# A change to a kernel

A Trainium2 kernel in raw Bass. Each change is traced through the code before it is run; then its result is given, and at the end why.

## The inputs

From the reference program:

~~~python
D_MODEL = 1024
BATCH = 1
SEQ = 512
DEPTH = 2
DEC_BATCH = 8
DEC_SEQ = 8
PAST_LEN = 256
PAGE_SIZE = 128
D_MIX = D_MODEL
D_A = D_MIX // 2
H_A = 8
DH_A = D_A // H_A
CHUNK = 128
D_B = D_MIX - D_A
H_B = 4
DV = D_B // H_B
DK = DV // 2
D_QK = H_B * 2 * DK
D_IN = 2 * D_A + 2 * D_QK + D_B
Q_BLOCK = 128
ATTN_SCALE = DK ** -0.5
NEG_INF = -1e30
N_GROUPS = 4
E_PER = 4
N_EXP = N_GROUPS * E_PER
TOP_K = 2
D_E = 256
EPS = 1e-6
kernel_name = "hymba_chunkmlp_diffattn_hmoe_step"
_drawn_inputs = setup_inputs
def setup_inputs(seed: int = 0) -> dict:
    key = jax.random.key(seed)
    ks = jax.random.split(key, 26)
    n_pages = PAST_LEN // PAGE_SIZE
    n_used = DEC_BATCH * n_pages
    n_pool = n_used + n_used // 4
    f = jnp.float32
    nrm = lambda k, shape, s: jax.random.normal(k, shape, f) * s
    gain = lambda k, shape: 1.0 + 0.02 * jax.random.normal(k, shape, f)
    page_table = jax.random.permutation(ks[4], n_pool)[:n_used].reshape(DEC_BATCH, n_pages).astype(jnp.int32)
    return {
        "x_prompt": nrm(ks[0], (BATCH, SEQ, D_MODEL), 1.0),
        "x_sample": nrm(ks[1], (DEC_BATCH, DEC_SEQ, D_MODEL), 1.0),
        "cache_k": nrm(ks[2], (DEPTH, n_pool, PAGE_SIZE, H_B, 2 * DK), 1.0),
        "cache_v": nrm(ks[3], (DEPTH, n_pool, PAGE_SIZE, H_B, DV), 1.0),
        "page_table": page_table,
        "norm1_g": gain(ks[5], (DEPTH, D_MODEL)),
        "w_in": nrm(ks[6], (DEPTH, D_MODEL, D_IN), D_MODEL ** -0.5),
        "a_vnorm_g": gain(ks[7], (DEPTH, D_A)),
        "a_ws": nrm(ks[8], (DEPTH, H_A, CHUNK, CHUNK), CHUNK ** -0.5),
        "a_bs": 1.0 + nrm(ks[9], (DEPTH, H_A, CHUNK), 0.02),
        "qn_g": gain(ks[10], (DEPTH, DK)),
        "kn_g": gain(ks[11], (DEPTH, DK)),
        "lam_q1": nrm(ks[12], (DEPTH, DK), 0.1),
        "lam_k1": nrm(ks[13], (DEPTH, DK), 0.1),
        "lam_q2": nrm(ks[14], (DEPTH, DK), 0.1),
        "lam_k2": nrm(ks[15], (DEPTH, DK), 0.1),
        "b_onorm_g": gain(ks[16], (DEPTH, DV)),
        "w_out": nrm(ks[17], (DEPTH, D_MIX, D_MODEL), D_MIX ** -0.5),
        "norm2_g": gain(ks[18], (DEPTH, D_MODEL)),
        "router_g": nrm(ks[19], (DEPTH, D_MODEL, N_GROUPS), D_MODEL ** -0.5),
        "router_e": nrm(ks[20], (DEPTH, D_MODEL, N_EXP), D_MODEL ** -0.5),
        "w_gate": nrm(ks[21], (DEPTH, N_EXP, D_MODEL, D_E), D_MODEL ** -0.5),
        "w_up": nrm(ks[22], (DEPTH, N_EXP, D_MODEL, D_E), D_MODEL ** -0.5),
        "w_down": nrm(ks[23], (DEPTH, N_EXP, D_E, D_MODEL), D_E ** -0.5),
    }
def setup_inputs(seed=0):
    import zlib
    import numpy as np
    out = dict(_drawn_inputs(seed))
    spreads = {}
    factors = {'a_vnorm_g': 8.108, 'a_bs': 9.624, 'b_onorm_g': 2.966, 'norm2_g': 4.162}
    for name, (base, spread) in spreads.items():
        noise = np.random.default_rng([zlib.crc32(name.encode()), seed]).standard_normal(out[name].shape)
        drawn = base * np.exp(spread * noise) if base else spread * noise
        out[name] = __import__('jax').numpy.asarray(drawn.astype(out[name].dtype))
    for name, factor in factors.items():
        out[name] = (out[name] * factor).astype(out[name].dtype)
    return out
~~~

## The kernel

This version passes the check below. Parts that the changes do not touch are left out, as marked.

~~~python
import math
from contextlib import ExitStack, contextmanager
import numpy as np
import concourse.bass as bass
from concourse import mybir
ALU = mybir.AluOpType
ACT = mybir.ActivationFunctionType
AX = mybir.AxisListType
F32 = mybir.dt.float32
BF16 = mybir.dt.bfloat16
P = 128
L = 2
D = 1024
KD = D // P
NT = 5
TP = 4
TOK = NT * P
PLACE = (0, 1, 2, 4, 3)
SEQ = (0, 1, 2, TP, TP - 1)
LOW, HIGH = slice(0, P // 2), slice(P // 2, P)
NB, NS = 8, 8
NROW = NB * NS
H = 4
DK, DV = 64, 128
# ... lines 25 to 27 left out
E, G, EG = 16, 4, 4
DE = 256
NR = G + E
EPS = 1e-6
SCALE = DK ** -0.5
W = 512
HALF = KD // 2
PIECE = HALF * W
RING = 6
N_IN = 10
N_OUT = 4
N_DENSE = N_IN + N_OUT
PER_EXPERT = 3
BUFFERS = RING + 4
W_LAYER = N_DENSE + E * PER_EXPERT
EXTRA = 12
PER_LAYER = W_LAYER + EXTRA * PER_EXPERT
SKIP = 65536.0
CREDIT = 8
# ... lines 47 to 54 left out
C_ID, C_CAUSAL, C_BATCH, C_SPREAD, C_FIRST = (slice(i * P, (i + 1) * P) for i in range(5))
# ... lines 56 to 58 left out
C_ROWS = slice(8 * P + 64, 8 * P + 64 + NT * 4)
# ... lines 60 to 65 left out
STILL = 3
CLASSES = [[0], [1], [2], [e for e in range(STILL, E) if e % EG != EG - 1], [e for e in range(E) if e % EG == EG - 1]]
FIRST_PLACE = [0, 1, 2, STILL, E - G]
SLOTS = [[(0, 0, 128)], [(1, 0, 128)], [(2, 0, 128)], [(3, 0, 128)], [(7, 0, 96), (3, P, 32)], [(4, 0, 128)], [(9, 0, 64), (10, 0, 64)], [(5, 0, 128)],
         [(6, 0, 128)], [(11, 0, 64), (15, 0, 64)], [(8, 0, 96), (12, P, 32)], [(12, 0, 128)], [(13, 0, 128)], [(14, 0, 128)]]
NSLOT = len(SLOTS)
# ... lines 72 to 78 left out
    def __init__(self, sem, name, totals, start=0, answers=None):
        self.sem, self.name, self.totals = sem, name, totals
# ... lines 81 to 87 left out
    def inc(self, *label, by=1):
        self.local += by
        self.where[(Count.layer, *label)] = (self.local, tuple(n for n, _, _ in Count.loops))
        return self.sem, by
# ... lines 92 to 98 left out
    def at(self, *label, less=0):
        local, names = (self.answers or self).where.get((Count.layer, *label), (1 + less, ()))
        return self.sem, self.value(local - less + (self.begin if self.answers else 0), names)
    def now(self, more=0):
        return self.value(self.local + more, [n for n, _, _ in Count.loops])
# ... lines 104 to 108 left out
def only_if(eng, cond, body, arrivals=(), uncounted=(), otherwise=None):
    before = {c: c.local for c in Count.every}
    with eng.If(cond):
        body()
    after = {c: c.local for c in Count.every}
# ... lines 114 to 127 left out
def extras(eng, n_extra, slot, done=None, otherwise=None, **moved):
    def pair(key, number, q):
        slot(key, 0, number, q)
        only_if(eng, n_extra > number + 1, lambda: slot(key, 1, number + 1, q), **moved)
    def others():
        with turns(eng, "extra") as q:
            only_if(eng, n_extra > q * 2 + 2, lambda: pair("x", q * 2 + 2, q), **moved)
    def first():
        pair("e", 0, 0)
        only_if(eng, n_extra > 2, others, **moved)
        if done:
            done()
    only_if(eng, n_extra > 0, first, otherwise=otherwise, **moved)
@contextmanager
def turns(eng, name):
    before = {c: c.local for c in Count.every}
# ... lines 144 to 151 left out
def program(nc, totals, d):
    Count.loops, Count.every, Count.layer = [], [], 0
    with ExitStack() as ctx:
        def sb(name, shape, dt=F32):
            return ctx.enter_context(nc.sbuf_tensor(name, shape, dt))
        def count(name, start=0, answers=None):
# ... lines 158 to 163 stand in the diff
        hT = hT_cols[:, :].rearrange("p (k t) -> p k t", k=KD)
        spare = ring[:, RING - 2:RING, :].rearrange("p a n -> p (a n)")
        e_sb = spare[:, 0:2048].rearrange("p (b m k) -> p b m k", b=2, m=2)
        aT = spare[:, 2048:3072].rearrange("p (b j k) -> p b j k", b=2, j=4)
        es = spare[:, 3072:3072 + 768].rearrange("p (b k) -> p b k", b=2)
        cat_cols = sb("cat", [P, KD * TOK])
# ... lines 170 to 179 left out
        par = sb("par", [P, NPAR])
        ws = sb("ws", [P, HA, P])
        g1_sb = sb("g1_sb", [P, L, KD])
# ... lines 183 to 188 stand in the diff
        oS = sb("oS", [P, W])
        fold = sb("fold", [P, 64])
        c32 = sb("c32", [P, NC32])
# ... lines 192 to 202 left out
        y_low, y_high = (cols[:, :].rearrange("p (t n) -> p t n", t=NT) for cols in (qk, cat_cols))
        y_sb = hn
        others = [kc[:, :, :, :].rearrange("p c h t -> p (c h t)"), vc[:, :, :, :].rearrange("p c g n -> p (c g n)"),
                  v[:, 0:TP, :].rearrange("p t n -> p (t n)"), kva[:, 0:TP, :].rearrange("p t n -> p (t n)")]
        first_rows = ws[:, :, :].rearrange("p h t -> p (h t)")
# ... lines 208 to 212 left out
        M = sb("M", [P, NT * E], BF16)
        placed = o_sb[:, 0, 0:400].rearrange("p (i n) -> p i n", i=5)
        gates = o_sb[:, 0, 400:480].rearrange("p (t e) -> p t e", t=NT)
        placed_by = o_sb[:, 1, 0:NT * E].rearrange("p (t n) -> p t n", t=NT)
        order_of = cat_cols[:, 256:512].rearrange("p (n e) -> p n e", n=E)
        moved = cat_cols[:, 3840:3840 + NT * (E - STILL) * E].rearrange("p (t n e) -> p t n e", t=NT, n=E - STILL)
# ... lines 219 to 224 stand in the diff
        half = sb("half", [P, 64])
        pages = sb("pages", [1, NB * PAGES], mybir.dt.int32)
        ps = ctx.enter_context(nc.psum_tensor("ps", [P, 8, 512], F32))
        stat = {}
        used = 0
# ... lines 230 to 236 stand in the diff
        ident, identb = c32[:, C_ID], c16[:, B_ID]
        FIRST = {"S0": 0, "J": 1, "T0": 2, "T1": 3, "S1": 4, "I": 5, "O": 6, "F": 7}
        full = {u: count(f"full_{u}") for u in FIRST}
        read = {u: count(f"read_{u}", 1, full[u]) for u in FIRST}
        def bank(u, k=0):
            return ps[:, FIRST[u] + k, :]
        landed = [count(f"landed_{s}") for s in range(BUFFERS)]
        piece_used = count("piece_used", CREDIT)
# ... lines 245 to 250 left out
        k_stored, va_stored, v_stored, stored = count("k_stored"), count("va_stored"), count("v_stored"), count("stored")
        act_s, dve_s, pool_s = count("act_s"), count("dve_s"), count("pool_s")
        dve_c, pool_c = count("dve_c"), count("pool_c")
        pool_passed = ctx.enter_context(nc.semaphore("pool_passed"))
        x_ready = count("x_ready", NT)
        h_stored, h_last = count("h_stored"), count("h_last")
        hs_in = [count(f"hs_in{b}") for b in range(2)]
        hs_used = [count(f"hs_used{b}", 1) for b in range(2)]
# ... lines 259 to 264 stand in the diff
        block = ctx.enter_context(nc.Block())
        GROUPS = [range(0, 1), range(1, 2), range(2, 3), range(3, 7), range(7, 11), range(11, NSLOT)]
        GROUPS += [range(E + 4 * i, E + 4 * i + 4) for i in range(EXTRA // 4)]
        EXTRA_AT = {"e": W_LAYER, "x": W_LAYER + 2 * PER_EXPERT}
        INDEX_AT = {1: 3, 3: 4, 5: 5, 7: 6, 9: 7, 11: 8}
# ... lines 270 to 275 stand in the diff
            return [(slice(P - sum(w for _, _, w in SLOTS[n][i:]), P - sum(w for _, _, w in SLOTS[n][i + 1:])), pos, first)
                    for i, (pos, first, _) in enumerate(SLOTS[n])]
# ... lines 278 to 295 left out
        PASSED = list(dict.fromkeys(where for _, where in USES))
        FREED = {where: [part for part in LOADS if LAST_USE[part] == where] for where in PASSED}
        GONE = [part for where in PASSED for part in FREED[where]]
# ... lines 299 to 301 left out
        holds = {}
        for j, part in enumerate(LOADS):
            holds[part] = STEADY[j] if j < BUFFERS else holds[GONE[j - BUFFERS]]
# ... lines 305 to 310 stand in the diff
                return N_DENSE + (i - N_DENSE - BUFFERS) + 1
            if earlier:
# ... lines 313 to 324 left out
        SAMPLE_OUT = "J"
# ... lines 326 to 339 left out
        def _(sp):
# ... lines 341 to 346 left out
            for l in layers():
                expert_at = {}
                for i in [*(AHEAD if l else range(RING)), *range(RING, W_LAYER)]:
# ... lines 350 to 369 left out
                    if i >= N_DENSE:
                        pos, part = LOADS[i - N_DENSE]
                        if pos >= STILL:
                            if pos not in expert_at:
                                if not expert_at:
                                    sp.wait_ge(*dve_s.at("order"))
                                expert_at[pos] = sp.value_load(order[0:1, pos:pos + 1], min_val=0, max_val=E - 1)
                            at = expert_at[pos] * PER_EXPERT + (l * W_LAYER + N_DENSE + part)
                        else:
# ... lines 379 to 384 stand in the diff
                    for j in range(PER_EXPERT):
                        i = EXTRA_AT[key] + b * PER_EXPERT + j
                        sp.wait_ge(piece_used.sem, l * PER_LAYER + q * (2 * PER_EXPERT) + (max(i - RING + 1, W_LAYER) + CREDIT))
# ... lines 388 to 399 stand in the diff
        @block.gpsimd
        def _(pool):
            nc.gpsimd.memset(half[:, :], -0.5).then_inc(*pool_c.inc("half"))
            pool.dma_start(pages[:, :], d["pages"]).then_inc(*pages_in.inc(by=16))
            def wait(sem, value):
                pool.wait_ge(sem, value)
                pool.sem_inc(pool_passed, 1)
            def rsqrt(dst, src, n, size, label, at=slice(0, P)):
                wait(pool_c.sem, pool_c.now())
                nc.gpsimd.tensor_scalar(stat["ms"][at, 0:n], src, 1.0 / size, EPS, ALU.mult, ALU.add).then_inc(*pool_c.inc())
                wait(pool_c.sem, pool_c.now())
                nc.gpsimd.tensor_tensor(dst, stat["ms"][at, 0:n], half[at, 0:n], ALU.pow).then_inc(*pool_c.inc(*label))
# ... lines 412 to 420 left out
            for l in layers():
# ... lines 422 to 429 left out
                for t in range(NT):
                    wait(*act_s.at("ss1", t))
                    rsqrt(stat["rs"][:, t:t + 1], stat["ss"][:, t:t + 1], 1, D, ("rs1", t))
                    if t == 2:
                        if l == 0:
                            par_load()
                        pool.dma_start(ws[:, :, :], d["ws"][bass.DynSlice(l, 1), :, :, :].rearrange("a p h t -> (a p) h t")).then_inc(*ws_in.inc("ws", by=16))
                if l == 0:
                    wait(*dve_s.at("blank"))
                    for t in range(NT):
                        pool.dma_start(y_rows[TOK + t * P:TOK + (t + 1) * P, :], blank).then_inc(*blank_out.inc(by=16))
                    wait(pages_in.sem, 16)
                    wait(blank_out.sem, blank_out.now())
                if l:
                    wait(piece_used.sem, l * PER_LAYER + CREDIT)
                for b in range(2):
                    keys_load(b, l)
                    values_load(b, l)
                for t in range(NT):
                    wait(*dve_s.at("ssk", t))
# ... lines 450 to 500 left out
                def gather(b, index, key, landed):
                    if key[0] in "ex":
                        wait(*hs_used[b].at("tr", *key))
                    else:
                        wait(*hs_used[b].at("tr", *(key if key[0] == "m" else ("m", last_slot(b))), less=int(key[0] == "m")))
                    pool.indirect_dma_start(hs[:, b, :], None, h_rows, bass.IndirectOffsetOnAxis(index, 0),
                                            bounds_check=TOK - 1, oob_is_err=False).then_inc(*landed.inc("hs", *key, by=16))
                def scatter(b, index, key, landed):
# ... lines 509 to 515 stand in the diff
                    wait(*dve_s.at("rows", min(g for g, es in enumerate(GROUPS) if m in es)))
# ... lines 517 to 525 stand in the diff
                        n_extra = pool.value_load(flags[0:1, 0:1], min_val=0, max_val=EXTRA)
                        def first_extra():
# ... lines 528 to 534 stand in the diff
                            return table[:, number + E + more:number + E + more + 1]
                        nc.gpsimd.tensor_copy(icur[:, b, c:c + 1], table[:, bass.DynSlice(number + (E + more), 1)]).then_inc(*pool_c.inc())
                        wait(pool_c.sem, pool_c.now())
# ... lines 538 to 550 stand in the diff
            pending = []
            def mm(out, lhsT, rhs, start=True, stop=True, inc=None, tr=False, loose=False):
                if tr:
                    ins = pe.transpose(out, lhsT, rhs)
                else:
                    ins = pe.matmul(out, lhsT, rhs, start=start, stop=stop, skip_group_check=loose)
# ... lines 557 to 998 left out
        def _(act):
# ... lines 1000 to 1011 left out
            for l in layers():
# ... lines 1013 to 1154 left out
                def act_turned(b, key):
                    act.wait_ge(*full["J"].at("actT", *key))
                    nc.scalar.copy(actT[:, b, :, :], bank("J")[:, 0:2 * P].rearrange("p (f t) -> p f t", f=2)).then_inc(*read["J"].inc("actT", *key))
# ... lines 1158 to 1169 stand in the diff
                    if 1 <= n < NSLOT:
                        act_turned((n - 1) % 2, ("m", n - 1))
                    if n < NSLOT:
# ... lines 1173 to 1179 stand in the diff
                            rows = NROW if t == TP else P
                            act.dma_start(y_low[0:rows, t, :], y_rows[TOK + PLACE[t] * P:TOK + PLACE[t] * P + rows, :]).then_inc(*early_in[t].inc("early", by=16))
# ... lines 1182 to 1185 left out
                n_extra = extra_slots(act, "act")
                def slot(key, b, number, q):
# ... lines 1188 to 1193 left out
                def high_load(t):
                    n = NROW if t == TP else P
                    act.dma_start(y_high[0:n, t, :], y_rows[PLACE[t] * P:PLACE[t] * P + n, :]).then_inc(*high_in[t].inc("high", by=16))
                def scattered_mains():
                    for b in range(2):
                        act.wait_ge(*y_out[b].at("y", "m", last_slot(b)))
# ... lines 1200 to 1205 stand in the diff
                            act.wait_ge(*dve_s.at("low", t))
                            act.dma_start(y_low[0:n, t, :], y_rows[TOK + PLACE[t] * P:TOK + PLACE[t] * P + n, :]).then_inc(*low_in[t].inc("low", by=16))
                        if t >= 2:
                            high_load(t - 2)
                def load_high():
# ... lines 1211 to 1217 stand in the diff
            def link(ins):
                ins.then_inc(*dve_c.inc())
                dve.wait_ge(dve_c.sem, dve_c.now())
            vec.memset(x[NROW:P, TP, :], 0.0)
            vec.memset(v[LOW, TP, :], 0.0)
            vec.memset(blank, 0.0).then_inc(*dve_s.inc("blank"))
            def constants():
# ... lines 1225 to 1227 left out
                rows = c32[:, C_ROWS].rearrange("p (t c) -> p t c", c=4)
# ... lines 1229 to 1247 left out
            for l in layers():
# ... lines 1249 to 1325 left out
                link(vec.scalar_tensor_tensor(stat["rowf"], c32[:, C_MAP1], neglam, c32[:, C_MAP0], ALU.mult, ALU.add))
# ... lines 1327 to 1378 left out
                        vec.tensor_tensor(groups(o, H, DV), groups(bank("O"), H, DV), wide(stat["r0"][:, 4 * (t % 2):4 * (t % 2) + 4], H, DV), ALU.mult
                                          ).then_inc(*read["O"].inc("o", t))
# ... lines 1381 to 1480 left out
                    vec.tensor_copy(lg[:, t, :], bank("O")[:, t * NR:(t + 1) * NR]).then_inc(*read["O"].inc("logits", t))
# ... lines 1482 to 1511 left out
                        ins = vec.scalar_tensor_tensor(R[:, at], bank("I")[:, at], 1.0, M[:, at], ALU.add, ALU.mult)
# ... lines 1513 to 1553 left out
                vec.tensor_reduce(work[:, 0:1], bank("I")[:, 0:3], AX.X, ALU.add).then_inc(*read["I"].inc("first"))
# ... lines 1555 to 1562 left out
                link(vec.scalar_tensor_tensor(R[:, mine], bank("I")[:, mine], 1.0, M[:, mine], ALU.add, ALU.mult))
                vec.tensor_tensor(first_hot, place[:, TP - 1, 0:1].to_broadcast([P, P]), iota[:, 0:P], ALU.is_equal).then_inc(*dve_s.inc("late_hot"))
                vec.tensor_copy(stat["cnt"], bank("I")[:, NT * E:(NT + 1) * E]).then_inc(*read["I"].inc("ranks", NT))
# ... lines 1566 to 1572 left out
                    link(vec.scalar_tensor_tensor(size, stat["cnt"], float(E), c32[:, C_TIE], ALU.mult, ALU.add))
# ... lines 1574 to 1582 left out
                def places_by_size():
# ... lines 1584 to 1589 left out
                    low = rows_of[:, :, STILL:E, 3]
                    link(vec.tensor_scalar(low, both, 1000.0, None, ALU.is_gt))
                    link(vec.scalar_tensor_tensor(placed_by[:, :, STILL:E], low, -1024.0, both, ALU.mult, ALU.add))
                def index(g):
                    dve.wait_ge(*full["I"].at("idx", g))
                    n = len(GROUPS[g])
                    cols = bank("I")[:, 0:4 * n].rearrange("p (s c) -> p s c", c=4)
# ... lines 1597 to 1602 stand in the diff
                    dve.wait_ge(*dve_s.at("idx", g))
                def main_group(g):
                    for s in GROUPS[g]:
                        for at, pos, first in shares(s):
                            ins = one_hot(s, at, placed_by[:, :, pos], first)
                    ins.then_inc(*dve_s.inc("onehot", g))
# ... lines 1609 to 1612 left out
                        link(vec.tensor_reduce(stat["vt"], work.rearrange("p (t e) -> p t e", t=NT), AX.X, ALU.add))
                        link(vec.scalar_tensor_tensor(work, work, 0.5, selB, ALU.is_gt, ALU.mult))
                        link(vec.tensor_reduce(stat["rank"][:, 0:NT], work.rearrange("p (t e) -> p t e", t=NT), AX.X, ALU.add))
                        link(vec.tensor_copy(rows_ofx[:, s - E, :, 3], stat["rank"][:, 0:NT]))
# ... lines 1617 to 1625 left out
                    link(vec.tensor_copy(stat["ex"].rearrange("p (t n) -> p t n", t=NT), lg[:, :, G:NR]))
                    link(vec.tensor_reduce(stat["gm"], lgg, AX.X, ALU.max))
                    link(vec.tensor_tensor(lgg, lgg, wide(stat["gm"], NT, G), ALU.subtract))
                    link(vec.tensor_reduce(stat["em"], ex, AX.X, ALU.max))
                    link(vec.tensor_tensor(ex, ex, wide(stat["em"], NT * G, EG), ALU.subtract))
                    vec.tensor_copy(lg[:, :, G:20], stat["ex"].rearrange("p (t n) -> p t n", t=NT)).then_inc(*dve_s.inc("lgsub"))
                def gate_values():
# ... lines 1633 to 1636 left out
                    link(vec.tensor_copy(stat["ex"].rearrange("p (t n) -> p t n", t=NT), lg[:, :, G:20]))
                    link(vec.tensor_tensor(stat["ex"], stat["ex"], M[:, :], ALU.mult))
                    link(vec.tensor_reduce(stat["es"], ex, AX.X, ALU.add))
                    link(vec.scalar_tensor_tensor(stat["es"], stat["goh"], -1.0, stat["es"], ALU.mult, ALU.add))
                    link(vec.tensor_scalar(stat["es"], stat["es"], 1.0, 1e-30, ALU.add, ALU.max))
                    link(vec.reciprocal(stat["em"], stat["es"]))
                    em = stat["em"].rearrange("p (t g) -> p t g", t=NT)
                    link(vec.tensor_tensor(em, em, wide(stat["gw"], NT, G), ALU.mult))
                    g80 = gates[:, :, :].rearrange("p t e -> p (t e)")
                    link(vec.tensor_tensor(groups(g80, NT * G, EG), ex, wide(stat["em"], NT * G, EG), ALU.mult))
                    for a, sel in enumerate((selA, selB)):
                        link(vec.tensor_tensor(work, g80, sel, ALU.mult))
                        link(vec.tensor_reduce(stat["gAB"][:, a * NT:(a + 1) * NT], work.rearrange("p (t e) -> p t e", t=NT), AX.X, ALU.add))
                def late_gates():
                    late, lower = stat["late"], stat["gAB"][:, NT:2 * NT]
                    link(vec.scalar_tensor_tensor(work, win, 0.5, selB, ALU.is_gt, ALU.mult))
# ... lines 1653 to 1658 stand in the diff
                    link(vec.tensor_tensor(caps, order_of.rearrange("p n e -> p e n"), across(c32[:, C_CAP], E, E), ALU.mult))
                    link(vec.tensor_reduce(cap, caps, AX.X, ALU.add))
                    link(vec.tensor_tensor(over, stat["cnt"], cap, ALU.subtract))
# ... lines 1662 to 1664 left out
                    pairs = cmpA.rearrange("p n j -> p (n j)")[:, 0:E * E].rearrange("p (a b) -> p a b", a=E)
                    link(vec.tensor_tensor(pairs, nov.unsqueeze(1).to_broadcast([P, E, E]), groups(c32[:, C_TRI], E, E), ALU.mult))
                    link(vec.tensor_reduce(ovb, pairs, AX.X, ALU.add))
                    link(vec.tensor_reduce(stat["vt"][:, 0:1], nov, AX.X, ALU.add))
                    vec.tensor_copy(flags[:, 0:1], stat["vt"][:, 0:1])
# ... lines 1670 to 1692 left out
                def add_rows(t, gate, rows, arrival):
                    n = NROW if t == TP else P
                    dve.wait_ge(*arrival)
                    return vec.scalar_tensor_tensor(x[0:n, t, :], rows[0:n, t, :], gate[0:n, :], x[0:n, t, :], ALU.mult, ALU.add)
                def add_low(t):
                    add_rows(t, stat["gAB"][:, NT + t:NT + t + 1], y_low, early_in[t].at("early")).then_inc(*dve_s.inc("low", t))
                    dve.wait_ge(*dve_s.at("low", t))
                def gated(b, key):
                    dve.wait_ge(*act_s.at("sil", *key))
                    vec.tensor_tensor(act_sb[:, b, :], sil[:, b, :], bank(f"S{b}")[:, DE:2 * DE], ALU.mult).then_inc(*read[f"S{b}"].inc("gu", *key))
                in_turned(0, ("m", 0), (0,))
# ... lines 1704 to 1711 left out
                for n in range(NSLOT):
# ... lines 1713 to 1721 left out
                        gate_values()
                    if n == 4:
# ... lines 1724 to 1748 stand in the diff
                        add_high(t)
                    if l + 1 < L:
                        Count.layer = l + 1
# ... lines 1752 to 1754 left out
                            turned(t - 1)
                        if t == NT:
# ... lines 1757 to 1763 stand in the diff
    def blocks(w):
        k, n = w.shape
# ... lines 1766 to 1768 left out
    for l in range(L):
        parts = w[l * W_LAYER:(l + 1) * W_LAYER]
        cols = blocks(w_in[l])
# ... lines 1772 to 1807 left out
    for i, es in enumerate(CLASSES):
# ... lines 1809 to 1815 left out
    rows = np.zeros((P, NT, 4))
# ... lines 1817 to 1827 left out
    row, key = np.arange(32), np.arange(64)
    for g in range(PAIRS):
        ok = (key[None, :] // NS == 2 * g + row[:, None] // (2 * NS)) & (key[None, :] % NS <= row[:, None] % NS)
        at = B_SAMPLE.start + g * P
# ... lines 1832 to 1847 left out
def kernel(**inputs):
# ... lines 1849 to 1852 left out
    for _ in range(2):
        nc = bacc.Bacc("TRN2", target_bir_lowering=False, num_devices=1)
# ... lines 1855 to 1860 stand in the diff
~~~

## The check

Each version is built for the chip and then run in the instruction-level simulator with its race detector on. The run must end, and the outputs must be finite and agree with the reference within bounds. A version can fail by a data race, a semaphore race, a deadlock, NaN or inf, wrong values, a read of memory that it has not written, or a refusal by the build. The simulator fills memory that was never written with NaN and refuses most reads of bytes that still belong to an earlier tile.

## Change 1, to the kernel above

~~~diff
--- before.py
+++ after.py
@@ -158,6 +158,8 @@
             return Count(ctx.enter_context(nc.semaphore(name)), name, totals, start, answers)
         h_rows = nc.dram_tensor("h_rows", [TOK, D], F32).ap()
         y_rows = nc.dram_tensor("y_rows", [2 * TOK, D], F32).ap()
+        x_rows = nc.dram_tensor("x_rows", [TOK, D], F32).ap()
+        g_rows = nc.dram_tensor("g_rows", [TOK, 2], F32).ap()
         x = sb("x", [P, NT, D])
         ring = sb("ring", [P, RING, PIECE])
         hT_cols = sb("hT", [P, KD * TOK])
@@ -183,6 +185,8 @@
         kc = sb("kc", [P, 2, H, PAGES * P])
         vc = sb("vc", [P, 2, PAGES, W])
         blank = vc[:, 0, :, :].rearrange("p g n -> p (g n)")
+        g_pair = sb("g_pair", [P, NT, 2])
+        g_slot = sb("g_slot", [P, 3, 2])
         sqj = sb("sqj", [P, 2, W])
         tmp = sb("tmp", [P, W])
         o_sb = sb("o_sb", [P, 2, W])
@@ -219,6 +223,7 @@
         order = sb("order", [P, E], mybir.dt.int32)
         igat = sb("igat", [P, E + EXTRA + 2], mybir.dt.uint32)
         isca = sb("isca", [P, E + EXTRA], mybir.dt.uint32)
+        ilow = sb("ilow", [P, 3], mybir.dt.uint32)
         ifirst = sb("ifirst", [P, 1], mybir.dt.uint32)
         icur = sb("icur", [P, 2, 2], mybir.dt.uint32)
         flags = sb("flags", [P, 16], mybir.dt.int32)
@@ -230,7 +235,7 @@
         for name, w in [("ss", NT), ("rs", NT), ("ssk", 8 * NT), ("rsk", 8 * NT), ("ssa", NT), ("rsa", NT),
                         ("sso", 4 * NT), ("rso", 4 * NT), ("mx", 8), ("nb", 8), ("sm", 16), ("co", 8), ("r0", 8),
                         ("mxs", 4), ("nbs", 4), ("sms", 4), ("lam", 4), ("gm", 5), ("gs", 5), ("gw", 5),
-                        ("rank", 100), ("goh", 20), ("em", 20), ("es", 20), ("ex", 80), ("ms", 8), ("rowf", 1), ("gAB", 10), ("cnt", 16), ("nov", 16), ("ovb", 16), ("vt", 5), ("size", 16), ("at", 16), ("cap", 16), ("late", 5), ("tab", 1)]:
+                        ("rank", 100), ("goh", 20), ("em", 20), ("es", 20), ("ex", 80), ("ms", 8), ("rowf", 1), ("gAB", 10), ("cnt", 16), ("nov", 16), ("ovb", 16), ("vt", 5), ("size", 16), ("at", 16), ("cap", 16), ("late", 5), ("tab", 1), ("done", 15), ("main", 5)]:
             stat[name] = st[:, used:used + w]
             used += w
         assert used <= 640
@@ -259,6 +264,10 @@
         y_out = [count(f"y_out{b}") for b in range(2)]
         hs_inx = [count(f"hs_inx{b}") for b in range(2)]
         y_outx = [count(f"y_outx{b}") for b in range(2)]
+        x_kept, g_kept, fin_out = count("x_kept"), count("g_kept"), count("fin_out")
+        stored_again = count("stored_again")
+        main_in, x_again = ([count(f"{n}_in{t}") for t in range(NT)] for n in ("main", "x_again"))
+        xg_in, gg_in, yg_in = ([count(f"{n}_in{i}") for i in range(3)] for n in ("xg", "gg", "yg"))
         early_in, low_in, high_in = ([count(f"{n}_in{t}") for t in range(NT)] for n in ("early", "low", "high"))
         id_in, blank_out = count("id_in"), count("blank_out")
         passed = {e: ctx.enter_context(nc.semaphore(f"passed_{e}")) for e in ("sp", "act", "dve", "pe")}
@@ -270,6 +279,8 @@
         PLACES_AT = {1: 3, 3: 4, 5: 5, 6: 6, 8: 7, 10: 8}
         LAST = [n for n, parts in enumerate(SLOTS) if parts[0][0] >= E - G][0]
         LOW_AT = {LAST + 1: (0, 1), LAST + 2: (2, 3, 4)}
+        FIN = tuple(range(LAST, NSLOT))
+        assert len(FIN) == 3 and all(len(SLOTS[n]) == 1 and SLOTS[n][0][1:] == (0, P) for n in FIN)
         def last_slot(b, below=NSLOT):
             return max(n for n in range(below) if n % 2 == b)
         def shares(n):
@@ -305,6 +316,15 @@
         SLOT = [*((i if i < N_IN else i + 2) % RING for i in range(N_DENSE)), *(holds[part] for part in LOADS), *(EXTRA_BUFFERS[j % RING] for j in range(EXTRA * PER_EXPERT))]
         def piece(i):
             return ring[:, SLOT[i], :] if SLOT[i] < RING else others[SLOT[i] - RING]
+        FIN_FREE = len(GONE) - 7
+        def freed_buffer(j):
+            c = holds[GONE[j]]
+            return ring[:, c, :] if c < RING else others[c - RING]
+        x_slot = dict(zip(FIN, (first_rows, sqj[:, :, :].rearrange("p a n -> p (a n)"), hT_cols[:, 4 * D:5 * D])))
+        y_last, yg_first = cat_cols[:, 2560:2560 + D], cat_cols[:, 2560 + D:2560 + 2 * D]
+        yg_slot = dict(zip(FIN, (yg_first, freed_buffer(FIN_FREE)[:, 0:D], freed_buffer(FIN_FREE)[:, D:2 * D])))
+        def y_main(t):
+            return freed_buffer(FIN_FREE - 3 + t // 2)[:, t % 2 * D:(t % 2 + 1) * D]
         def freed_before(i):
             earlier = [j for j in range(i) if SLOT[j] == SLOT[i]]
             if i >= N_DENSE and earlier and earlier[-1] >= N_DENSE:
@@ -379,6 +399,31 @@
                             at = l * W_LAYER + N_DENSE + pos * PER_EXPERT + part
                     sp.dma_start(piece(i), d["w"][bass.DynSlice(at, 1), :, :].rearrange("a p n -> (a p) n")
                                  ).then_inc(*landed[SLOT[i]].inc("w", i, by=16))
+                def last_rows():
+                    for t in range(NT):
+                        sp.dma_start(x_rows[PLACE[t] * P:(PLACE[t] + 1) * P, :], x[:, t, :]).then_inc(*x_kept.inc("x", by=16))
+                    sp.wait_ge(*dve_s.at("pairs"))
+                    for t in range(NT):
+                        sp.dma_start(g_rows[PLACE[t] * P:(PLACE[t] + 1) * P, :], g_pair[:, t, :]).then_inc(*g_kept.inc("g", by=16))
+                    for b in range(2):
+                        sp.wait_ge(*y_out[b].at("y", "m", last_slot(b, LAST)))
+                    for t in range(NT):
+                        sp.dma_start(y_low[:, t, :], y_rows[TOK + PLACE[t] * P:TOK + (PLACE[t] + 1) * P, :]).then_inc(*early_in[t].inc("early", by=16))
+                    sp.wait_ge(piece_used.sem, l * PER_LAYER + (N_DENSE + FIN_FREE + CREDIT))
+                    for t in range(NT):
+                        n = NROW if t == TP else P
+                        sp.dma_start(y_main(t)[0:n, :], y_rows[PLACE[t] * P:PLACE[t] * P + n, :]).then_inc(*main_in[t].inc("main", by=16))
+                    for t in range(NT):
+                        sp.wait_ge(*dve_s.at("sum", t))
+                        sp.dma_start(d["y"][PLACE[t] * P:(PLACE[t] + 1) * P, :], x[:, t, :]).then_inc(*stored.inc("main", by=16))
+                    sp.wait_ge(*fin_out.at("fin"))
+                def store_again():
+                    for t in range(NT):
+                        sp.wait_ge(x_ready.sem, L * NT + t + 1)
+                        sp.dma_start(d["y"][PLACE[t] * P:(PLACE[t] + 1) * P, :], x[:, t, :]).then_inc(*stored_again.inc("again", by=16))
+                    sp.wait_ge(*stored_again.at("again"))
+                if l == L - 1:
+                    last_rows()
                 n_extra = extra_slots(sp, "sp")
                 def load(key, b, number, q):
                     e = sp.value_load(flags[0:1, bass.DynSlice(number + 1, 1)] if key == "x" else flags[0:1, number + 1:number + 2], min_val=0, max_val=E - 1)
@@ -388,12 +433,8 @@
                         sp.dma_start(piece(i),
                                      d["w"][bass.DynSlice(l * W_LAYER + e * PER_EXPERT + (N_DENSE + j), 1), :, :].rearrange("a p n -> (a p) n")
                                      ).then_inc(*landed[SLOT[i]].inc("w", i, by=16))
-                extras(sp, n_extra, load, arrivals=landed)
-            for t in range(NT):
-                n = NROW if t == TP else P
-                sp.wait_ge(x_ready.sem, L * NT + t + 1)
-                sp.dma_start(d["ys"] if t == TP else d["yp"][t * P:(t + 1) * P, :], x[0:n, t, :]).then_inc(*stored.inc(by=16))
-            sp.wait_ge(stored.sem, stored.now())
+                extras(sp, n_extra, load, done=store_again if l == L - 1 else None, arrivals=landed, uncounted=[stored_again])
+            sp.wait_ge(*stored.at("main"))
             sp.wait_ge(*v_stored.at("v"))
             sp.wait_ge(*va_stored.at("va"))
             sp.wait_ge(*k_stored.at("k"))
@@ -509,7 +550,8 @@
                     for u in ("J", "I") if key == ("m", NSLOT - 1) else ("O",):
                         wait(*read[u].at("down", *key))
                     rows = y_rows[0:TOK, :] if key[0] == "m" and key[1] >= LAST else y_rows
-                    pool.indirect_dma_start(rows, bass.IndirectOffsetOnAxis(index, 0), y_sb[:, b, :], None,
+                    result = y_last if l == L - 1 and key == ("m", NSLOT - 1) else y_sb[:, b, :]
+                    pool.indirect_dma_start(rows, bass.IndirectOffsetOnAxis(index, 0), result, None,
                                             bounds_check=rows.shape[0] - 1, oob_is_err=False).then_inc(*landed.inc("y", *key, by=16))
                 wait(*h_last.at("h"))
                 def gather_main(m):
@@ -517,9 +559,35 @@
                     gather(m % 2, igat[:, m:m + 1], ("m", m), hs_in[m % 2])
                 for m in range(1, 3):
                     gather_main(m)
+                def final_rows():
+                    wait(*x_kept.at("x"))
+                    wait(*g_kept.at("g"))
+                    wait(*pool_c.at("g_slot"))
+                    for i, n in enumerate(FIN):
+                        for out, table, landed in ((x_slot[n], x_rows, xg_in[i]), (g_slot[:, i, :], g_rows, gg_in[i])):
+                            pool.indirect_dma_start(out, None, table, bass.IndirectOffsetOnAxis(igat[:, n:n + 1], 0),
+                                                    bounds_check=TOK - 1, oob_is_err=False).then_inc(*landed.inc("in", by=16))
+                def lower_rows():
+                    for b in range(2):
+                        wait(*y_out[b].at("y", "m", last_slot(b, LAST)))
+                    wait(*dve_s.at("idx", len(GROUPS) - 1))
+                    for i, n in enumerate(FIN):
+                        if i == 1:
+                            wait(piece_used.sem, l * PER_LAYER + (N_DENSE + FIN_FREE + 1 + CREDIT))
+                        pool.indirect_dma_start(yg_slot[n], None, y_rows, bass.IndirectOffsetOnAxis(ilow[:, i:i + 1], 0),
+                                                bounds_check=2 * TOK - 1, oob_is_err=False).then_inc(*yg_in[i].inc("in", by=16))
+                def final_out(n):
+                    wait(*dve_s.at("fin", n))
+                    wait(*stored.at("main"))
+                    pool.indirect_dma_start(d["y"], bass.IndirectOffsetOnAxis(igat[:, n:n + 1], 0), x_slot[n], None,
+                                            bounds_check=TOK - 1, oob_is_err=False).then_inc(*fin_out.inc("fin", by=16))
+                if l == L - 1:
+                    nc.gpsimd.memset(g_slot[:, :, :], 0.0).then_inc(*pool_c.inc("g_slot"))
                 for n in range(NSLOT):
                     if n + 3 < NSLOT:
                         gather_main(n + 3)
+                    if l == L - 1 and n == LAST - 1:
+                        final_rows()
                     if n == NSLOT - 2:
                         wait(*dve_s.at("flags"))
                         wait(*dve_s.at("idx", len(GROUPS) - 1))
@@ -528,7 +596,13 @@
                             gather(b, igat[:, E + b:E + b + 1], ("x0", b), hs_inx[b])
                         for b in (1, 0):
                             only_if(pool, n_extra > b, first_extra, uncounted=hs_inx)
-                    scatter(n % 2, isca[:, n:n + 1], ("m", n), y_out[n % 2])
+                    if l < L - 1 or n < LAST:
+                        scatter(n % 2, isca[:, n:n + 1], ("m", n), y_out[n % 2])
+                    if l == L - 1 and n == LAST - 1:
+                        lower_rows()
+                if l == L - 1:
+                    for n in FIN:
+                        final_out(n)
                 def move(key, b, number, q):
                     def rows_at(table, more, c):
                         if key == "e":
@@ -538,13 +612,16 @@
                         return icur[:, b, c:c + 1]
                     def next_in():
                         gather(b, rows_at(igat, 2, 0), (key, b), hs_inx[b])
+                    if l == L - 1 and (key, b) == ("e", 0):
+                        for n in FIN:
+                            scatter(n % 2, isca[:, n:n + 1], ("m", n), y_out[n % 2])
                     wait(*read["O"].at("down", key, b))
                     if (key, b) == ("e", 0):
                         for t in range(NT):
                             wait(*early_in[t].at("early"))
                     scatter(b, rows_at(isca, 0, 1), (key, b), y_outx[b])
                     only_if(pool, n_extra > number + 2, next_in, uncounted=hs_inx)
-                extras(pool, n_extra, move, uncounted=[*hs_inx, *y_outx])
+                extras(pool, n_extra, move, uncounted=[*hs_inx, *y_outx, *(y_out if l == L - 1 else [])])
         ATT = [(i, h) for i in range(TP) for h in range(H)]
         @block.tensor
         def _(pe):
@@ -1158,12 +1235,15 @@
                 def result(b, key, reused):
                     ends = key == ("m", NSLOT - 1)
                     act.wait_ge(*full["J" if ends else "O"].at("down", *key))
-                    if reused:
+                    if ends and l == L - 1:
+                        act.wait_ge(*dve_s.at("fin", NSLOT - 1))
+                    elif reused:
                         act.wait_ge(*y_out[b].at("y", "m", last_slot(b) if key[0] in "ex" else key[1] - 2))
                     if ends:
-                        nc.scalar.copy(y_sb[:, b, 0:W], bank("J")).then_inc(*read["J"].inc("down", *key))
+                        out = y_last if l == L - 1 else y_sb[:, b, :]
+                        nc.scalar.copy(out[:, 0:W], bank("J")).then_inc(*read["J"].inc("down", *key))
                         act.wait_ge(*full["I"].at("down", *key))
-                        nc.scalar.copy(y_sb[:, b, W:D], bank("I")).then_inc(*read["I"].inc("down", *key))
+                        nc.scalar.copy(out[:, W:D], bank("I")).then_inc(*read["I"].inc("down", *key))
                         return
                     nc.scalar.copy(y_sb[:, b, :], ps[:, 6:8, :].rearrange("p a n -> p (a n)")).then_inc(*read["O"].inc("down", *key))
                 for n in range(NSLOT + 1):
@@ -1173,7 +1253,7 @@
                         silu(n % 2, ("m", n))
                     if n == 2:
                         logits_exp()
-                    if n in LOW_AT:
+                    if n in LOW_AT and l < L - 1:
                         for b in range(2):
                             act.wait_ge(*y_out[b].at("y", "m", last_slot(b, LAST)))
                         for t in LOW_AT[n]:
@@ -1200,6 +1280,10 @@
                     act.wait_ge(*full["O"].at("down", "x", 1))
                 def load_again():
                     scattered_mains()
+                    if l == L - 1:
+                        act.wait_ge(*stored.at("main"))
+                        for t in range(NT):
+                            act.dma_start(x[:, t, :], x_rows[PLACE[t] * P:(PLACE[t] + 1) * P, :]).then_inc(*x_again[t].inc("x", by=16))
                     for t in range(NT + 2):
                         if t < NT:
                             n = NROW if t == TP else P
@@ -1211,7 +1295,7 @@
                     scattered_mains()
                     for t in range(NT):
                         high_load(t)
-                extras(act, n_extra, slot, done=load_again, otherwise=load_high)
+                extras(act, n_extra, slot, done=load_again, otherwise=load_high if l < L - 1 else None)
         @block.vector
         def _(dve):
             vec = nc.vector
@@ -1597,6 +1681,8 @@
                     s0 = GROUPS[g][0]
                     link(vec.tensor_reduce(work[:, 0:n], cols[:, :, 0:3], AX.X, ALU.add))
                     vec.tensor_scalar(igat[:, s0:s0 + n], work[:, 0:n], SKIP, None, ALU.add).then_inc(*dve_s.inc("rows", g))
+                    if tuple(GROUPS[g]) == FIN:
+                        vec.tensor_scalar(ilow[:, :], work[:, 0:n], SKIP + TOK, None, ALU.add)
                     vec.scalar_tensor_tensor(work[:, 4:4 + n], cols[:, :, 3], float(TOK), work[:, 0:n], ALU.mult, ALU.add).then_inc(*read["I"].inc("idx", g))
                     dve.wait_ge(*read["I"].at("idx", g))
                     vec.tensor_scalar(isca[:, s0:s0 + n], work[:, 4:4 + n], SKIP, None, ALU.add).then_inc(*dve_s.inc("idx", g))
@@ -1653,6 +1739,40 @@
                     link(vec.tensor_reduce(late, work.rearrange("p (t e) -> p t e", t=NT), AX.X, ALU.add))
                     link(vec.tensor_tensor(late, late, lower, ALU.mult))
                     link(vec.tensor_tensor(lower, lower, late, ALU.subtract))
+                def final_gates():
+                    first = SLOTS[LAST][0][0]
+                    spots = stat["done"].rearrange("p (t n) -> p t n", t=NT)
+                    at = placed_by[:, :, first:first + len(FIN)]
+                    link(vec.tensor_scalar(spots, at, 0.5, None, ALU.is_gt))
+                    link(vec.scalar_tensor_tensor(spots, at, P + 0.5, spots, ALU.is_lt, ALU.mult))
+                    link(vec.tensor_reduce(stat["main"], spots, AX.X, ALU.add))
+                    higher, lower = stat["gAB"][:, 0:NT], stat["gAB"][:, NT:2 * NT]
+                    link(vec.tensor_tensor(stat["main"], stat["main"], higher, ALU.mult))
+                    link(vec.tensor_tensor(stat["main"], higher, stat["main"], ALU.subtract))
+                    vec.tensor_copy(g_pair[:, :, 0], higher)
+                    vec.tensor_copy(g_pair[:, :, 1], lower).then_inc(*dve_s.inc("pairs"))
+                def add_main(t):
+                    n = NROW if t == TP else P
+                    dve.wait_ge(*main_in[t].at("main"))
+                    vec.scalar_tensor_tensor(x[0:n, t, :], y_main(t)[0:n, :], stat["main"][0:n, t:t + 1], x[0:n, t, :], ALU.mult, ALU.add
+                                             ).then_inc(*dve_s.inc("sum", t))
+                def slot_lower(n):
+                    i = FIN.index(n)
+                    for arrived in (xg_in[i], gg_in[i], yg_in[i]):
+                        dve.wait_ge(*arrived.at("in"))
+                    vec.scalar_tensor_tensor(x_slot[n], yg_slot[n], g_slot[:, i, 1:2], x_slot[n], ALU.mult, ALU.add).then_inc(*dve_s.inc("lower", n))
+                def slot_higher(n):
+                    i = FIN.index(n)
+                    dve.wait_ge(*dve_s.at("lower", n))
+                    if n < NSLOT - 1:
+                        dve.wait_ge(*read["O"].at("down", "m", n))
+                        vec.scalar_tensor_tensor(x_slot[n], y_sb[:, n % 2, :], g_slot[:, i, 0:1], x_slot[n], ALU.mult, ALU.add).then_inc(*dve_s.inc("fin", n))
+                        return
+                    for c, u in enumerate(("J", "I")):
+                        dve.wait_ge(*full[u].at("down", "m", n))
+                        cols = x_slot[n][:, c * W:(c + 1) * W]
+                        ins = vec.scalar_tensor_tensor(cols, bank(u), g_slot[:, i, 0:1], cols, ALU.mult, ALU.add)
+                    ins.then_inc(*dve_s.inc("fin", n))
                 def extra_plan():
                     over, cap, nov, ovb = stat["size"], stat["cap"], stat["nov"], stat["ovb"]
                     caps = cmpB.rearrange("p n j -> p (n j)")[:, 0:E * E].rearrange("p (e n) -> p e n", e=E)
@@ -1724,25 +1844,50 @@
                         extra_plan()
                     if n == 5:
                         late_gates()
+                        if l == L - 1:
+                            final_gates()
                     if n in INDEX_AT:
                         index(INDEX_AT[n])
                     if n + 1 < NSLOT:
                         in_turned((n + 1) % 2, ("m", n + 1))
                     gated(n % 2, ("m", n))
-                    for t in LOW_AT.get(n - 1, ()):
+                    if l < L - 1:
+                        for t in LOW_AT.get(n - 1, ()):
+                            add_low(t)
+                    elif n == NSLOT - 2:
+                        dve.wait_ge(*x_kept.at("x"))
+                        for t in range(NT):
+                            add_low(t)
+                        add_main(0)
+                        add_main(1)
+                    elif n == NSLOT - 1:
+                        for t in range(2, NT):
+                            add_main(t)
+                        for work in (slot_lower, slot_higher):
+                            for m in FIN:
+                                work(m)
+                if l < L - 1:
+                    for t in LOW_AT[NSLOT - 1]:
                         add_low(t)
-                for t in LOW_AT[NSLOT - 1]:
-                    add_low(t)
                 n_extra = extra_slots(dve, "dve")
                 def slot(key, b, number, q):
                     in_turned(b, (key, b))
                     gated(b, (key, b))
                 def add_late():
+                    if l == L - 1:
+                        link(vec.tensor_tensor(stat["late"], stat["late"], stat["gAB"][:, NT:2 * NT], ALU.add))
                     for t in range(NT):
+                        if l == L - 1:
+                            dve.wait_ge(*x_again[t].at("x"))
                         link(add_rows(t, stat["late"][:, t:t + 1], y_low, low_in[t].at("low")))
-                extras(dve, n_extra, slot, done=add_late)
+                    if l == L - 1:
+                        for t in range(NT):
+                            add_high(t)
                 def add_high(t):
                     add_rows(t, stat["gAB"][:, t:t + 1], y_high, high_in[t].at("high")).then_inc(*x_ready.inc())
+                extras(dve, n_extra, slot, done=add_late)
+                if l == L - 1:
+                    continue
                 scaled, turned = norm_tile("h1", "rs1", g1_sb[:, min(l + 1, L - 1), :])
                 for t in range(NT + 1):
                     if t < NT:
@@ -1757,7 +1902,7 @@
                             sums("k", 1)
                         Count.layer = l
         return totals
-_SHAPES = [("yp", (4 * P, D)), ("ys", (NROW, D)), ("kp", (L, TP, P, W)), ("vp", (L, TP, P, W)), ("ks", (L, NROW, W)),
+_SHAPES = [("y", (TOK, D)), ("kp", (L, TP, P, W)), ("vp", (L, TP, P, W)), ("ks", (L, NROW, W)),
            ("vs", (L, NROW, W)), ("cvs", (L, NROW, W))]
 def layout(a):
     f = np.float32
@@ -1855,6 +2000,8 @@
         build(nc, arrays, totals)
     r = run_bass_kernel_spmd(nc, [{f"in_{n}": v for n, v in arrays.items()}], core_ids=[0]).results[0]
     o = {n: r[f"out_{n}"] for n, _ in _SHAPES}
-    return (o["yp"].reshape(1, 4 * P, D), o["ys"].reshape(NB, NS, D), o["kp"].reshape(L, 1, 4 * P, H, 2 * DK),
+    y = o["y"].reshape(NT, P, D)
+    yp, ys = y[[PLACE[t] for t in range(TP)]], y[PLACE[TP], 0:NROW]
+    return (yp.reshape(1, 4 * P, D), ys.reshape(NB, NS, D), o["kp"].reshape(L, 1, 4 * P, H, 2 * DK),
             o["vp"].reshape(L, 1, 4 * P, H, DV), o["ks"].reshape(L, NB, NS, H, 2 * DK), o["vs"].reshape(L, NB, NS, H, DV),
             o["cvs"].reshape(L, NB, NS, HA * DHA))
~~~

### Trace

1. Hunks in order.
 - DRAM: `x_rows`, `g_rows`. SBUF: `g_pair`, `g_slot`, `ilow`, `stat["done"]`, `stat["main"]`.
 - Semaphores: `x_kept`, `g_kept`, `fin_out`, `stored_again`, `main_in`, `x_again`, `xg_in`, `gg_in`, `yg_in`.
 - `FIN`, `FIN_FREE`, `freed_buffer`, `x_slot`, `y_last`, `yg_slot`, `y_main` overlay ring, `others`, `ws`, `sqj`, `hT`, `cat`.
 - SP gains `last_rows` and `store_again`. It now increments `early_in[t]` in layer 1, and `stored` gets the label "main".
 - Pool gains `final_rows`, `lower_rows`, `final_out`; the FIN scatters move into the first extra.
 - ACT: `result` takes `y_last` in layer 1; the low loads run only for `l < L - 1`; `load_again` reloads x.
 - DVE: `ilow`, `final_gates`, `add_main`, `slot_lower`, `slot_higher`; the tail is reordered.
 - One output `y` replaces `yp` and `ys`.

2. FIN. Slot 9 starts with position 11, slot 10 with 8, slot 11 with 12, so with `E - G` = 12 the value of `LAST` is 11 and `FIN` = (11, 12, 13). Each has one part with first 0 and width 128, so the assert holds. The `st` columns grow by 20 under `used <= 640`; the old widths sum to about 560, so that assert is not strained.

3. Freed buffers. `LOADS` has 48 parts and 10 buffers, so load 47 takes over GONE[37]. `FIN_FREE` = 41. `y_main` uses GONE[38..40] and SP waits for `N_DENSE + 41 + CREDIT`, which covers GONE[0..40]. `yg_slot[12]` and `yg_slot[13]` use GONE[41], and Pool waits for one more. No main load takes these again. Each is 2048 columns, two rows of D. Extra weight loads come after `last_rows`, which waits on "sum" and "fin". This closes.

4. Are the rows read ever unwritten? `blank` fills `y_rows[TOK:2*TOK]` in all five tiles, so the full 128-row `y_low` load is defined. The upper half still holds layer 0 rows for tokens of FIN slots, and `stat["main"]` is made zero for them, so finite times zero adds nothing. `x[NROW:P, TP, :]` is zeroed by the `vec.memset`. Gathers with skipped indices leave old bytes; `g_slot` is cleared, and the `x_slot` areas held data earlier. `vec.tensor_scalar(ilow...)` reads `work` after `link`. This closes as far as the printed lines go.

5. Can the last slot deadlock in layer 1? Pool at n = 10 gathers slot 13 and then waits `x_kept`. SP reaches the x stores after its last weight load, which needs GONE[37]; that needs PE work in slot 11 or before, whose gathers were issued. `lower_rows` waits for slots 9 and 10 scattered and for GONE[41], work of about slot 11 whose rows are already requested. ACT `result` of slot 13 waits "fin" 13, and DVE `slot_higher(13)` waits "lower" 13, which DVE itself increments, and `full["J"]` and `full["I"]`. No cycle.

6. PSUM banks J and I in slot 13: DVE reads both, then increments "fin", and only then does ACT read them. The PSUM page of the Trainium skill reports an error for two engines reading one bank and quadrant at once; the wait `act.wait_ge(*dve_s.at("fin", NSLOT - 1))` keeps them apart.

7. FIN scatters in the extras: slots 11 and 12 lie in `y_sb[:, 1]` and `y_sb[:, 0]`, slot 13 in `y_last`. ACT's extra `result` waits `y_out[b]` at `last_slot(b)`, and `load_again` waits the same before `high_load` overwrites `cat`. `y_out` is listed as uncounted. This closes.

8. `early_in[t]` now has two incrementers: ACT in layer 0 (`if n in LOW_AT and l < L - 1`) and SP in layer 1 (`last_rows`). Which value does each label get? `inc` does `self.local += by` and stores `self.where[(Count.layer, *label)] = (self.local, ...)`. `local` therefore runs in the order in which the Python is traced, not in the order of time. Blocks are traced whole, one engine after another: `def _(sp)` over both layers, then Pool, PE, `def _(act)`, then DVE.
 - SP, layer 1: `early_in[t].inc("early", by=16)` makes local 16, where[(1, "early")] = 16.
 - ACT, layer 0: local becomes 32, where[(0, "early")] = 32.

9. Does anything correct this? `read[u]` is also incremented by two engines, ACT and DVE, yet its `at` uses `(self.answers or self).where`, the order of `full[u]`. `early_in` is made by `count(f"{n}_in{t}")` with no `answers`, so its own `where` decides. The bodies of `layers()` and `value` are left out. The printed `inc` shows a plain running sum, and the label key with `Count.layer` suggests one running sum over both layers. A per-layer reset would be an escape, and none is printed. The second build in `for _ in range(2)` traces in the same order.

10. Following the values: DVE in layer 0 runs `add_low(t)`, which does `dve.wait_ge(*early_in[t].at("early"))`, value 32. During layer 0 only ACT's load posts, giving 16. The other 16 come from SP in layer 1, behind `sp.wait_ge(*dve_s.at("pairs"))`. "pairs" is issued by DVE in layer 1, after the blocked layer 0 wait. DVE waits on SP and SP waits on DVE. Before the change ACT alone incremented the semaphore, so layer 0 was 16 and layer 1 was 32.

11. Had the run got past that, layer 1's wait of 16 would be met by layer 0's load, leaving the new `y_low` load unordered. That comes later than the stop.

12. Remaining places. `stored`, `main_in`, `fin_out`, `x_kept` and `g_kept` each have one incrementing engine, and their repeated labels keep the last total (80 for `stored`, 48 for `fin_out`). Every store to `d["y"]` from Pool waits for `stored` at "main". The host reorders tiles by `PLACE`, matching the store rows.

13. Weighing: the certain-looking fault is the trace-order count of `early_in`, met in layer 0 on every schedule, where DVE waits for 32 with 16 available. It rests on the unseen `layers()` not resetting `local`. The forecast is a hang.

Verdict before the run: it deadlocks (chance of passing: 29 in 100).

### Result

The version deadlocked.

~~~text
DeadlockException: Deadlock detected!
simulate(): machine quiescent with 6 timeline(s) still parked — deadlock:
  Core 0: DVE waits for SP, SP waits for PE, PE waits for DVE.
  The program has branches, so an instruction said to be still to come may never run.
  Core 0: DVE is stuck at I-10953 (TensorScalarPtr, kernel.py:1816): early_in0 (Sem190) is 16 and must be >= 32. SP I-1370 (DMACopy, kernel.py:411) would add 16, but comes 149 instructions after I-863, where SP is stuck.
  Core 0: SP is stuck at I-863 (DMACopy, kernel.py:400): piece_used (Sem126) is 106 and must be >= 107. PE I-6579 (Matmult, kernel.py:633) would add 1, but comes 144 instructions after I-6406, where PE is stuck; 78 more instructions would add to it.
  Core 0: PE is stuck at I-6406 (EventSemaphore, just before kernel.py:631): x_ready (Sem154) is 5 and must be >= 6. DVE I-11092 (TensorScalarPtr, kernel.py:1816) would add 1, but comes 80 instructions after I-10953, where DVE is stuck; 10 more instructions would add to it.
  Core 0: ACT is stuck at I-9221 (EventSemaphore, just before kernel.py:1094): x_ready (Sem154) is 5 and must be >= 6. DVE I-11092 (TensorScalarPtr, kernel.py:1816) would add 1, but comes 80 instructions after I-10953, where DVE is stuck; 10 more instructions would add to it.
  Core 0: PL is stuck at I-2835 (EventSemaphore, just before kernel.py:450): act_s (Sem148) is 65 and must be >= 66. ACT I-9222 (Activation, kernel.py:1094) would add 1, but comes 1 instruction after I-9221, where ACT is stuck; 59 more instructions would add to it.
~~~

## Why change 1 failed

Another version passed the same check. Against the failing version (the hunks that bear on the fault; one other is left out):

~~~diff
--- before.py
+++ after.py
@@ -266,7 +266,7 @@
         y_outx = [count(f"y_outx{b}") for b in range(2)]
         x_kept, g_kept, fin_out = count("x_kept"), count("g_kept"), count("fin_out")
         stored_again = count("stored_again")
-        main_in, x_again = ([count(f"{n}_in{t}") for t in range(NT)] for n in ("main", "x_again"))
+        main_in, lower_in, x_again = ([count(f"{n}_in{t}") for t in range(NT)] for n in ("main", "lower", "x_again"))
         xg_in, gg_in, yg_in = ([count(f"{n}_in{i}") for i in range(3)] for n in ("xg", "gg", "yg"))
         early_in, low_in, high_in = ([count(f"{n}_in{t}") for t in range(NT)] for n in ("early", "low", "high"))
         id_in, blank_out = count("id_in"), count("blank_out")
@@ -408,7 +408,7 @@
                     for b in range(2):
                         sp.wait_ge(*y_out[b].at("y", "m", last_slot(b, LAST)))
                     for t in range(NT):
-                        sp.dma_start(y_low[:, t, :], y_rows[TOK + PLACE[t] * P:TOK + (PLACE[t] + 1) * P, :]).then_inc(*early_in[t].inc("early", by=16))
+                        sp.dma_start(y_low[:, t, :], y_rows[TOK + PLACE[t] * P:TOK + (PLACE[t] + 1) * P, :]).then_inc(*lower_in[t].inc("early", by=16))
                     sp.wait_ge(piece_used.sem, l * PER_LAYER + (N_DENSE + FIN_FREE + CREDIT))
                     for t in range(NT):
                         n = NROW if t == TP else P
@@ -618,7 +620,7 @@
                     wait(*read["O"].at("down", key, b))
                     if (key, b) == ("e", 0):
                         for t in range(NT):
-                            wait(*early_in[t].at("early"))
+                            wait(*(early_in if l < L - 1 else lower_in)[t].at("early"))
                     scatter(b, rows_at(isca, 0, 1), (key, b), y_outx[b])
                     only_if(pool, n_extra > number + 2, next_in, uncounted=hs_inx)
                 extras(pool, n_extra, move, uncounted=[*hs_inx, *y_outx, *(y_out if l == L - 1 else [])])
@@ -1815,7 +1817,7 @@
                     dve.wait_ge(*arrival)
                     return vec.scalar_tensor_tensor(x[0:n, t, :], rows[0:n, t, :], gate[0:n, :], x[0:n, t, :], ALU.mult, ALU.add)
                 def add_low(t):
-                    add_rows(t, stat["gAB"][:, NT + t:NT + t + 1], y_low, early_in[t].at("early")).then_inc(*dve_s.inc("low", t))
+                    add_rows(t, stat["gAB"][:, NT + t:NT + t + 1], y_low, (early_in if l < L - 1 else lower_in)[t].at("early")).then_inc(*dve_s.inc("low", t))
                     dve.wait_ge(*dve_s.at("low", t))
                 def gated(b, key):
                     dve.wait_ge(*act_s.at("sil", *key))
~~~

In layer 1 the change adds SP as a second incrementer of `early_in[t]`, in `last_rows`; ACT keeps the layer 0 load. `inc` does `self.local += by` and files the total under the label, in tracing order, and `early_in` has no `answers`. SP's block is traced before ACT's, so SP's layer 1 load takes 16 and ACT's layer 0 load takes 32. DVE's layer 0 `add_low` therefore waits for 32 where only ACT's 16 can arrive, as the message says: "early_in0 (Sem190) is 16 and must be >= 32".

The missing 16 is SP I-1370, 149 instructions beyond I-863, where SP waits on `piece_used`. PE, which would raise that count, is stuck before `x_ready` reaches 6, and I-11092 on DVE would raise that. The cycle is DVE, SP, PE, DVE.

The repair gives SP's load its own `lower_in` and switches the layer 1 readers, in `add_low` and in Pool's `move`, to it. This is a cure: each of these two counts then has one incrementing engine. The rule comes from the code's `inc`; the values come from the message. The wait is a real semaphore wait with no reachable increment, so a chip would likely hang too (not run).

The repair's one hunk that is left out does not bear on this fault.

The trace in hindsight. Steps 8 to 10 decided it, and the message confirms 16 present, 32 needed and the left-out `layers()` not resetting `local`.

Step 10 gives "pairs" as what holds SP; SP in fact stopped earlier, at a weight load on `piece_used`, 106 against 107, through PE. The loop still closes on DVE.

Step 5 asked about the last slot only; its "No cycle" is not tested by this run, which stopped with DVE still in layer 0.

Step 2's width sum of "about 560" is wrong: the printed list, with the 20 new columns, adds to 605, so 585 before; still under 640.

Steps 3 and 4 rest partly on left-out lines. The second fault, step 11's early pass at 16, is absent from the passing version, where layer 1 waits on `lower_in`.

To carry over. When a change makes a second engine increment a semaphore whose wait values come from a running count kept while the code is traced, compare the tracing order of the two blocks with their run-time order.
